# A change to a kernel

A Trainium2 kernel in Tile. Each change is traced through the code before it is run; then its result is given, and at the end why.

## The inputs

From the reference program:

~~~python
D_MODEL = 2048
BATCH = 1
SEQ = 512
DEPTH = 1
CHUNK = 64
N_MIXERS = 4
CONV_KERNEL = 31
LN_EPS = 1e-5
RWKV_HEAD_DIM = 64
RWKV_HEADS = D_MODEL // RWKV_HEAD_DIM
DECAY_LORA = 96
AAA_LORA = 96
GATE_LORA = 256
GN_EPS = 64e-5
SHORT_KERNEL = 3
FOX_HEAD_DIM = 128
FOX_HEADS = D_MODEL // FOX_HEAD_DIM
Q_BLOCK = 128
D_FF = 4 * D_MODEL
RMS_EPS = 1e-6
kernel_name = "hybrid_conformer_rwkv7_shortconv_fox_trunk"
_drawn_inputs = setup_inputs
def setup_inputs(seed: int = 0) -> dict:
    key = jax.random.key(seed)
    ks = iter(jax.random.split(key, 48))
    D = D_MODEL
    nA, nB, nC, nD = (_n_layers_of(m) for m in range(N_MIXERS))
    H, N = RWKV_HEADS, RWKV_HEAD_DIM
    def nrm(shape, scale):
        return jax.random.normal(next(ks), shape, jnp.float32) * scale
    def gain(shape):
        return 1.0 + nrm(shape, 0.02)
    inp = {}
    inp["x"] = nrm((BATCH, SEQ, D), 1.0)
    inp["norm1_g"] = gain((DEPTH, D))
    inp["norm2_g"] = gain((DEPTH, D))
    inp["mlp_w1"] = nrm((DEPTH, D, D_FF), D ** -0.5)
    inp["mlp_w2"] = nrm((DEPTH, D_FF, D), D_FF ** -0.5)
    inp["cc_w_in"] = nrm((nA, D, 2 * D), D ** -0.5)
    inp["cc_b_in"] = nrm((nA, 2 * D), 0.02)
    inp["cc_dw"] = nrm((nA, CONV_KERNEL, D), CONV_KERNEL ** -0.5)
    inp["cc_dw_b"] = nrm((nA, D), 0.02)
    inp["cc_ln_g"] = gain((nA, D))
    inp["cc_ln_b"] = nrm((nA, D), 0.02)
    inp["cc_w_out"] = nrm((nA, D, D), D ** -0.5)
    inp["cc_b_out"] = nrm((nA, D), 0.02)
    inp["rw_mu"] = jax.random.uniform(next(ks), (nB, 6, D), jnp.float32)
    inp["rw_w_rkv"] = nrm((nB, 3, D, D), D ** -0.5)
    inp["rw_w0"] = jax.random.uniform(next(ks), (nB, D), jnp.float32, -6.0, -1.0)
    inp["rw_w1"] = nrm((nB, D, DECAY_LORA), D ** -0.5)
    inp["rw_w2"] = nrm((nB, DECAY_LORA, D), 0.5 * DECAY_LORA ** -0.5)
    inp["rw_a0"] = nrm((nB, D), 0.02)
    inp["rw_a1"] = nrm((nB, D, AAA_LORA), D ** -0.5)
    inp["rw_a2"] = nrm((nB, AAA_LORA, D), AAA_LORA ** -0.5)
    inp["rw_g1"] = nrm((nB, D, GATE_LORA), D ** -0.5)
    inp["rw_g2"] = nrm((nB, GATE_LORA, D), GATE_LORA ** -0.5)
    inp["rw_k_k"] = 0.85 + nrm((nB, D), 0.1)
    inp["rw_k_a"] = 1.0 + nrm((nB, D), 0.1)
    inp["rw_r_k"] = nrm((nB, H, N), 0.1)
    inp["rw_gn_g"] = gain((nB, D))
    inp["rw_gn_b"] = nrm((nB, D), 0.02)
    inp["rw_w_o"] = nrm((nB, D, D), D ** -0.5)
    inp["sc_w_in"] = nrm((nC, D, 3 * D), D ** -0.5)
    inp["sc_conv_w"] = nrm((nC, SHORT_KERNEL, D), SHORT_KERNEL ** -0.5)
    inp["sc_w_out"] = nrm((nC, D, D), D ** -0.5)
    w_qkv = nrm((nD, D, 3 * D), D ** -0.5)
    w_f = nrm((nD, D, FOX_HEADS), 0.1 * D ** -0.5)
    inp["fx_w_qkvf"] = jnp.concatenate([w_qkv, w_f], axis=-1)
    inp["fx_b_f"] = jax.random.uniform(next(ks), (nD, FOX_HEADS), jnp.float32, 1.0, 5.0)
    inp["fx_w_o"] = nrm((nD, D, D), D ** -0.5)
    inp["final_g"] = gain((D,))
    return inp
def setup_inputs(seed=0):
    import zlib
    import numpy as np
    out = dict(_drawn_inputs(seed))
    spreads = {}
    factors = {'norm1_g': 4.382,
     'norm2_g': 3.318,
     'cc_b_in': 4.415,
     'cc_ln_g': 4.163,
     'cc_ln_b': 5.001,
     'cc_b_out': 3.082,
     'final_g': 8.082,
     'cc_dw_b': 6.826}
    for name, (base, spread) in spreads.items():
        noise = np.random.default_rng([zlib.crc32(name.encode()), seed]).standard_normal(out[name].shape)
        drawn = base * np.exp(spread * noise) if base else spread * noise
        out[name] = __import__('jax').numpy.asarray(drawn.astype(out[name].dtype))
    for name, factor in factors.items():
        out[name] = (out[name] * factor).astype(out[name].dtype)
    return out
~~~

## The kernel

This version passes the check below.

~~~python
from contextlib import ExitStack
import numpy as np
import concourse.bacc as bacc
import concourse.bass as bass
import concourse.tile as tile
from concourse import mybir
from concourse._compat import with_exitstack
from concourse.bass_utils import run_bass_kernel_spmd
from concourse.masks import make_identity
F32 = mybir.dt.float32
F32R = mybir.dt.float32r
AF = mybir.ActivationFunctionType
ALU = mybir.AluOpType
PSUM = bass.MemoryType.PSUM
P = 128
T = 512
D = 2048
FF = 8192
NT = D // P
NTOK = T // P
KC = 31
LN_EPS = 1e-5
RMS_EPS = 1e-6
GROUP = 8
NG = FF // P // GROUP
POOL_TAPS = 6
V_G1, V_G2, V_BV, V_BG, V_DWB, V_LNG, V_LNB, V_BOUT = (16 * i for i in range(8))
V_DW = 128
V_END = V_DW + KC * NT
@with_exitstack
def trunk(ctx: ExitStack, tc: tile.TileContext, xT, vec, fg, w_in, w_out, w1, w2a, w2b, out):
    nc = tc.nc
    const = ctx.enter_context(tc.tile_pool(name="const", bufs=1))
    big = ctx.enter_context(tc.tile_pool(name="big", bufs=16))
    wts = ctx.enter_context(tc.tile_pool(name="wts", bufs=4))
    tmp = ctx.enter_context(tc.tile_pool(name="tmp", bufs=2))
    psm = ctx.enter_context(tc.tile_pool(name="psm", bufs=6, space=PSUM))
    psx = ctx.enter_context(tc.tile_pool(name="psx", bufs=2, space=PSUM))
    def bank(tag="mm"):
        return (psm if tag == "mm" else psx).tile([P, 512], F32, tag=tag, name=tag)
    class Stream:
        AHEAD = 4
        def __init__(self, items):
            self.items = items
            self.made = []
        def emit(self):
            src, eng = self.items[len(self.made)]
            raw = wts.tile([P, 1024], F32, tag="raw", name="raw", bufs=4)
            nc.sync.dma_start(out=raw, in_=src)
            hi = wts.tile([P, 1024], F32R, tag="wh", name="wh")
            lo = wts.tile([P, 1024], F32R, tag="wl", name="wl")
            nc.scalar.copy(out=hi, in_=raw)
            eng.tensor_tensor(out=lo, in0=raw, in1=hi.bitcast(F32), op=ALU.subtract)
            self.made.append((hi, lo))
        def get(self, i):
            while len(self.made) < min(i + 1 + self.AHEAD, len(self.items)):
                self.emit()
            return self.made[i]
    items = []
    for j in range(NT):
        items += [(w_in[j, c], nc.gpsimd if j > 1 or c == 3 else nc.vector) for c in range(4)]
    for q in range(4):
        items += [(w_out[q, c], nc.gpsimd) for c in range(8)]
    for g in range(NG):
        items += [(w1[g * GROUP + f, c], nc.gpsimd if c else nc.vector) for f in range(GROUP) for c in range(2)]
        if g < NG - 1:
            items += [(w2a[g, n, c], nc.gpsimd if c % 2 else nc.vector) for n in range(4) for c in range(4)]
        else:
            items += [(w2a[g, n, c], nc.gpsimd if c % 2 else nc.vector) for n in range(4) for c in range(2)]
    stream = Stream(items)
    cursor = [0]
    def chunk():
        got = stream.get(cursor[0])
        cursor[0] += 1
        return got
    v = const.tile([P, V_END], F32, name="v")
    nc.scalar.dma_start(out=v[:, :V_DW], in_=vec[:, :V_DW])
    def col(base, j):
        return v[:, base + j : base + j + 1]
    ident = const.tile([P, P], F32, name="ident")
    ones = const.tile([P, P], F32, name="ones")
    nc.vector.memset(ones, 1.0)
    mean1 = const.tile([P, P], F32, name="mean1")
    nc.vector.memset(mean1, 1.0 / P)
    eps_rms = const.tile([P, 1], F32, name="eps_rms")
    nc.vector.memset(eps_rms, RMS_EPS)
    eps_ln = const.tile([P, 1], F32, name="eps_ln")
    nc.vector.memset(eps_ln, LN_EPS)
    NU = 3
    us = [const.tile([P, KC - 1 + T], F32, name=f"u{i}") for i in range(NU)]
    for u in us:
        nc.vector.memset(u[:, : KC - 1], 0.0)
    def inv_sqrt(var, eps_tile, eps, n):
        s = tmp.tile([P, n], F32, tag="st", name="s", bufs=12)
        nc.scalar.activation(out=s, in_=var, func=AF.Sqrt, bias=eps_tile, scale=1.0)
        y = tmp.tile([P, n], F32, tag="st", name="y", bufs=12)
        nc.vector.reciprocal(out=y, in_=s)
        ve = tmp.tile([P, n], F32, tag="st", name="ve", bufs=12)
        nc.vector.tensor_scalar(out=ve, in0=var, scalar1=eps, scalar2=-0.5, op0=ALU.add, op1=ALU.mult)
        yy = tmp.tile([P, n], F32, tag="st", name="yy", bufs=12)
        nc.vector.tensor_tensor(out=yy, in0=y, in1=y, op=ALU.mult)
        nc.vector.tensor_tensor(out=yy, in0=yy, in1=ve, op=ALU.mult)
        r = tmp.tile([P, n], F32, tag="st", name="r", bufs=12)
        nc.vector.scalar_tensor_tensor(out=r, in0=yy, scalar=1.5, in1=y, op0=ALU.add, op1=ALU.mult)
        return r
    def col_sums(dst, acc):
        for b in range(NTOK):
            nc.tensor.matmul(out=dst[:, b : b + 1], lhsT=acc[:, b * P : (b + 1) * P], rhs=ones[:, 0:1], start=True, stop=True)
    def spread(cols):
        diag = tmp.tile([P, NTOK, P], F32, tag="row", name="diag", bufs=2)
        nc.vector.tensor_tensor(
            out=diag,
            in0=ident.unsqueeze(1).broadcast_to([P, NTOK, P]),
            in1=cols.unsqueeze(2).broadcast_to([P, NTOK, P]),
            op=ALU.mult,
        )
        ps = bank("ax")
        nc.tensor.matmul(out=ps, lhsT=ones, rhs=diag.rearrange("p b t -> p (b t)"), start=True, stop=True)
        return ps
    def split_scaled(src, g, name):
        hi = big.tile([P, T], F32R, tag="hh", name=f"{name}h")
        lo = big.tile([P, T], F32R, tag="hl", name=f"{name}l")
        nc.scalar.activation(out=hi, in_=src, func=AF.Copy, scale=g)
        nc.vector.scalar_tensor_tensor(out=lo, in0=src, scalar=g, in1=hi.bitcast(F32), op0=ALU.mult, op1=ALU.subtract)
        return hi, lo
    def mm3(ps, w, x, first, last):
        (wh, wl), (xh, xl) = w, x
        nc.tensor.matmul(out=ps, lhsT=wh, rhs=xh, start=first, stop=False)
        nc.tensor.matmul(out=ps, lhsT=wh, rhs=xl, start=False, stop=False)
        nc.tensor.matmul(out=ps, lhsT=wl, rhs=xh, start=False, stop=last)
    acc1 = const.tile([P, T], F32, name="acc1")
    acc2 = const.tile([P, T], F32, name="acc2")
    shift = const.tile([P, T], F32, name="shift")
    xt = [big.tile([P, T], F32, tag="xa", name=f"xt{k}") for k in range(NT)]
    h = [None] * NT
    pvg = [None] * NT
    def in_chunk(j, c):
        if c == 0:
            pvg[j] = (bank(), bank())
        wh, wl = chunk()
        for i in range(4):
            k = 4 * c + i
            for o, ps in zip((0, P), pvg[j]):
                sl = slice(i * 2 * P + o, i * 2 * P + o + P)
                mm3(ps, (wh[:, sl], wl[:, sl]), h[k], k == 0, k == NT - 1)
    def gate(j, row=None):
        pv, pg = pvg[j]
        u = us[j % NU]
        if row is not None:
            tv = tmp.tile([P, T], F32, tag="t", name="tv", bufs=4)
            nc.vector.tensor_tensor(out=tv, in0=row, in1=pv, op=ALU.mult)
            tg = tmp.tile([P, T], F32, tag="t", name="tg", bufs=4)
            nc.vector.tensor_tensor(out=tg, in0=row, in1=pg, op=ALU.mult)
            pv, pg = tv, tg
        sig = tmp.tile([P, T], F32, tag="t", name="sig", bufs=4)
        nc.scalar.activation(out=sig, in_=pg, func=AF.Sigmoid, bias=col(V_BG, j))
        if j > 0:
            sums(j - 1)
        nc.vector.scalar_tensor_tensor(out=u[:, KC - 1 :], in0=pv, scalar=col(V_BV, j), in1=sig, op0=ALU.add, op1=ALU.mult)
    def conv(j, pool_taps):
        u = us[j % NU]
        dj = big.tile([P, T], F32, tag="da", name=f"d{j}")
        def tap(k):
            return u[:, k : k + T], v[:, V_DW + j * KC + k : V_DW + j * KC + k + 1]
        pacc = None
        for k in range(pool_taps):
            a, w = tap(k)
            prod = tmp.tile([P, T], F32, tag="prod", name="prod", bufs=3)
            nc.scalar.activation(out=prod, in_=a, func=AF.Copy, scale=w)
            if k == 0:
                if j == 0:
                    first = prod
                    continue
                first = shift
            if pacc is None:
                pacc = tmp.tile([P, T], F32, tag="pacc", name="pacc")
                nc.gpsimd.tensor_tensor(out=pacc, in0=prod, in1=first, op=ALU.subtract if k == 0 else ALU.add)
            else:
                nc.gpsimd.tensor_tensor(out=pacc, in0=pacc, in1=prod, op=ALU.add)
        ca = [bank("ax"), bank("ax")]
        for n, k in enumerate(range(pool_taps, KC)):
            c = ca[n % 2]
            o = c if k < KC - 1 else dj
            a, w = tap(k)
            if n == 0:
                nc.vector.tensor_scalar(out=o, in0=a, scalar1=w, scalar2=col(V_DWB, j), op0=ALU.mult, op1=ALU.add)
            elif n == 1:
                nc.vector.tensor_scalar(out=o, in0=a, scalar1=w, scalar2=None, op0=ALU.mult)
            else:
                nc.vector.scalar_tensor_tensor(out=o, in0=a, scalar=w, in1=c, op0=ALU.mult, op1=ALU.add)
            if k == KC - 4:
                nc.vector.tensor_tensor(out=c, in0=c, in1=pacc, op=ALU.add)
            yield
        d.append(dj)
        nc.vector.tensor_tensor(out=dj, in0=dj, in1=ca[1 - n % 2], op=ALU.add)
    def sums(j):
        dj = d[j]
        if j == 0:
            ps = bank("ax")
            nc.tensor.matmul(out=ps, lhsT=mean1, rhs=dj, start=True, stop=True)
            nc.scalar.copy(out=shift, in_=ps)
            nc.vector.tensor_tensor(out=dj, in0=dj, in1=shift, op=ALU.subtract)
            nc.gpsimd.tensor_copy(out=acc1, in_=dj)
            nc.scalar.activation(out=acc2, in_=dj, func=AF.Square)
        else:
            nc.gpsimd.tensor_tensor(out=acc1, in0=acc1, in1=dj, op=ALU.add)
            sq = tmp.tile([P, T], F32, tag="t", name="sq", bufs=4)
            nc.scalar.activation(out=sq, in_=dj, func=AF.Square)
            nc.gpsimd.tensor_tensor(out=acc2, in0=acc2, in1=sq, op=ALU.add)
    def run(gen):
        for _ in gen:
            pass
    d = []
    for k in range(NT):
        nc.sync.dma_start(out=xt[k], in_=xT[:, k, :])
        if k % 4 == 0:
            stream.emit()
        h[k] = split_scaled(xt[k], col(V_G1, k), "x")
        if k == 0:
            nc.scalar.activation(out=acc1, in_=xt[k], func=AF.Square)
        else:
            sq = tmp.tile([P, T], F32, tag="t", name="sq", bufs=4)
            if k % 2:
                nc.vector.tensor_tensor(out=sq, in0=xt[k], in1=xt[k], op=ALU.mult)
            else:
                nc.scalar.activation(out=sq, in_=xt[k], func=AF.Square)
            nc.gpsimd.tensor_tensor(out=acc1, in0=acc1, in1=sq, op=ALU.add)
    make_identity(nc, ident)
    nc.sync.dma_start(out=v[:, V_DW:], in_=vec[:, V_DW:])
    for c in range(4):
        in_chunk(0, c)
    in_chunk(1, 0)
    st = bank("ax")
    col_sums(st, acc1)
    ms = tmp.tile([P, NTOK], F32, tag="st", name="ms", bufs=12)
    nc.vector.tensor_scalar(out=ms, in0=st[:, :NTOK], scalar1=1.0 / D, scalar2=None, op0=ALU.mult)
    r1 = spread(inv_sqrt(ms, eps_rms, RMS_EPS, NTOK))
    row1 = tmp.tile([P, T], F32, tag="row", name="row1", bufs=2)
    nc.scalar.copy(out=row1, in_=r1)
    for c in range(1, 4):
        in_chunk(1, c)
    gate(0, row1)
    taps0 = conv(0, 2)
    for k in range(NT):
        t = tmp.tile([P, T], F32, tag="t", name="hn", bufs=4)
        (nc.gpsimd if k % 2 else nc.vector).tensor_tensor(out=t, in0=xt[k], in1=row1, op=ALU.mult)
        h[k] = split_scaled(t, col(V_G1, k), "h")
        next(taps0)
    run(taps0)
    gate(1, row1)
    run(conv(1, POOL_TAPS))
    for j in range(2, NT - 1):
        for c in range(4):
            in_chunk(j, c)
        gate(j)
        if j < NT - 2:
            run(conv(j, POOL_TAPS))
    j = NT - 1
    H = T // 2
    PE_TAPS = (9, 9)
    ACT_TAPS = (6, 6)
    diags = tmp.tile([P, max(PE_TAPS), P], F32, tag="dg", name="dg", bufs=1)
    for n in range(max(PE_TAPS)):
        k = KC - 1 - n
        nc.scalar.activation(out=diags[:, n, :], in_=ident, func=AF.Copy, scale=v[:, V_DW + j * KC + k : V_DW + j * KC + k + 1])
    u = us[j % NU]
    dl = big.tile([P, T], F32, tag="da", name="dl")
    held = None
    class Half:
        def __init__(self, s):
            self.s = s
            self.sl = slice(s * H, (s + 1) * H)
            self.nv, self.np = ACT_TAPS[s], PE_TAPS[s]
        def tap(self, k):
            o = self.s * H + k
            return u[:, o : o + H], v[:, V_DW + j * KC + k : V_DW + j * KC + k + 1]
        def project(self, c):
            if c == 0:
                self.pv, self.pg = bank(), bank()
            wh, wl = held[c]
            for i in range(4):
                k = 4 * c + i
                x = (h[k][0][:, self.sl], h[k][1][:, self.sl])
                for o, ps in ((0, self.pv), (P, self.pg)):
                    sl = slice(i * 2 * P + o, i * 2 * P + o + P)
                    mm3(ps[:, :H], (wh[:, sl], wl[:, sl]), x, k == 0, k == NT - 1)
        def gate(self):
            sig = tmp.tile([P, H], F32, tag="t", name="sig", bufs=4)
            nc.scalar.activation(out=sig, in_=self.pg[:, :H], func=AF.Sigmoid, bias=col(V_BG, j))
            nc.vector.scalar_tensor_tensor(out=u[:, KC - 1 + self.s * H : KC - 1 + (self.s + 1) * H], in0=self.pv[:, :H],
                                           scalar=col(V_BV, j), in1=sig, op0=ALU.add, op1=ALU.mult)
        def act_taps(self, lo, hi):
            for k in range(lo, hi):
                a, w = self.tap(k)
                prod = tmp.tile([P, H], F32, tag="prod", name="prod", bufs=3)
                nc.scalar.activation(out=prod, in_=a, func=AF.Copy, scale=w)
                if k == 0:
                    self.pacc = tmp.tile([P, H], F32, tag="pah", name="pah")
                    nc.gpsimd.tensor_tensor(out=self.pacc, in0=prod, in1=shift[:, self.sl], op=ALU.subtract)
                else:
                    nc.gpsimd.tensor_tensor(out=self.pacc, in0=self.pacc, in1=prod, op=ALU.add)
        def pe_taps(self, lo, hi):
            if lo == 0:
                self.pe = bank()
            for n in range(lo, hi):
                nc.tensor.matmul(out=self.pe[:, :H], lhsT=diags[:, n, :], rhs=self.tap(KC - 1 - n)[0], start=n == 0, stop=n == self.np - 1)
        def dve_taps(self):
            dj = dl[:, self.sl]
            ca = [bank("ax")[:, :H], dj]
            end = KC - self.np
            for n, k in enumerate(range(self.nv, end)):
                c = ca[n % 2]
                a, w = self.tap(k)
                o = c
                if n == 0:
                    nc.vector.tensor_scalar(out=o, in0=a, scalar1=w, scalar2=col(V_DWB, j), op0=ALU.mult, op1=ALU.add)
                elif n == 1:
                    nc.vector.tensor_scalar(out=o, in0=a, scalar1=w, scalar2=None, op0=ALU.mult)
                else:
                    nc.vector.scalar_tensor_tensor(out=o, in0=a, scalar=w, in1=c, op0=ALU.mult, op1=ALU.add)
                yield
            nc.vector.tensor_tensor(out=dj, in0=dj, in1=ca[0], op=ALU.add)
            yield
            nc.vector.tensor_tensor(out=dj, in0=dj, in1=self.pacc, op=ALU.add)
            yield
            nc.vector.tensor_tensor(out=dj, in0=dj, in1=self.pe[:, :H], op=ALU.add)
        def cols(self, base, src, first, last):
            for b in range(2):
                o = b * P + (self.s * H if src.shape[-1] == T else 0)
                nc.tensor.matmul(out=self.st[:, base + b : base + b + 1], lhsT=src[:, o : o + P], rhs=ones[:, 0:1],
                                 start=first and b == 0, stop=last and b == 1)
        def base_sums(self):
            self.st = bank()
            self.cols(0, acc1, True, False)
            self.cols(2, acc2, False, False)
        def square(self):
            self.sq = tmp.tile([P, H], F32, tag="t", name="sq", bufs=4)
            nc.scalar.activation(out=self.sq, in_=dl[:, self.sl], func=AF.Square)
        def small(self, name):
            return tmp.tile([P, 2], F32, tag="st", name=name, bufs=12)
        def moments(self):
            m2 = tmp.tile([P, 4], F32, tag="st", name="m2", bufs=12)
            nc.vector.tensor_scalar(out=m2, in0=self.st[:, :4], scalar1=1.0 / D, scalar2=None, op0=ALU.mult)
            self.m, e2 = m2[:, :2], m2[:, 2:]
            var = self.small("var")
            nc.vector.tensor_tensor(out=var, in0=self.m, in1=self.m, op=ALU.mult)
            nc.vector.tensor_tensor(out=var, in0=e2, in1=var, op=ALU.subtract)
            self.var = self.small("var")
            nc.vector.tensor_scalar(out=self.var, in0=var, scalar1=0.0, scalar2=LN_EPS, op0=ALU.max, op1=ALU.add)
            self.root = self.small("root")
            nc.scalar.activation(out=self.root, in_=self.var, func=AF.Sqrt)
        def diag(self, cols):
            dg = tmp.tile([P, 2, P], F32, tag="row", name="diag", bufs=2)
            nc.vector.tensor_tensor(out=dg, in0=ident.unsqueeze(1).broadcast_to([P, 2, P]),
                                    in1=cols.unsqueeze(2).broadcast_to([P, 2, P]), op=ALU.mult)
            return dg
        def rstd(self):
            y = self.small("y")
            nc.vector.reciprocal(out=y, in_=self.root)
            yy = self.small("yy")
            nc.vector.tensor_tensor(out=yy, in0=y, in1=y, op=ALU.mult)
            nc.vector.scalar_tensor_tensor(out=yy, in0=yy, scalar=-0.5, in1=self.var, op0=ALU.mult, op1=ALU.mult)
            r = self.small("r")
            nc.vector.scalar_tensor_tensor(out=r, in0=yy, scalar=1.5, in1=y, op0=ALU.add, op1=ALU.mult)
            return r
        def put(self, i, dg):
            if i == 0:
                self.rows = bank("ax")
            nc.tensor.matmul(out=self.rows[:, i * H : (i + 1) * H], lhsT=ones, rhs=dg.rearrange("p b t -> p (b t)"), start=True, stop=True)
    vs = []
    def norm(k, halves, lo_eng):
        if len(vs) == k:
            vs.append((big.tile([P, T], F32R, tag="hh", name="vh"), big.tile([P, T], F32R, tag="hl", name="vl")))
        hi, lo = vs[k]
        for f, op in ((0, ALU.subtract), (1, ALU.mult)):
            for x in halves:
                nc.vector.tensor_tensor(out=d[k][:, x.sl], in0=d[k][:, x.sl], in1=x.rows[:, f * H : (f + 1) * H], op=op)
        sl = slice(halves[0].sl.start, halves[-1].sl.stop)
        vj = tmp.tile([P, sl.stop - sl.start], F32, tag="t", name="vj", bufs=4)
        nc.scalar.activation(out=vj, in_=d[k][:, sl], func=AF.Silu, scale=col(V_LNG, k), bias=col(V_LNB, k))
        nc.scalar.copy(out=hi[:, sl], in_=vj)
        lo_eng.tensor_tensor(out=lo[:, sl], in0=vj, in1=hi[:, sl].bitcast(F32), op=ALU.subtract)
    def out_mm(ps, w, k, sl, first):
        wh, wl = w
        hi, lo = vs[k]
        for a, x in ((wh, hi), (wl, hi), (wh, lo)):
            for n in range(4):
                wsl = slice((k % 2) * 512 + n * P, (k % 2) * 512 + (n + 1) * P)
                nc.tensor.matmul(out=ps[n][:, sl], lhsT=a[:, wsl], rhs=x[:, sl], start=first and a is wh and x is hi, stop=k == NT - 1 and x is lo)
    full = slice(0, T)
    with tc.manual_schedule():
        stream.AHEAD = 0
        held = [chunk() for _ in range(4)]
        A, B = Half(0), Half(1)
        c14 = conv(NT - 2, POOL_TAPS)
        for c in range(4):
            A.project(c)
        for _ in range(15):
            next(c14)
        A.gate()
        A.act_taps(0, A.nv)
        run(c14)
        for c in range(4):
            B.project(c)
        sums(NT - 2)
        stream.emit()
        stream.emit()
        ta, tb = A.dve_taps(), B.dve_taps()
        for _ in range(5):
            next(ta)
        B.gate()
        B.act_taps(0, 5)
        A.pe_taps(0, 4)
        A.base_sums()
        A.pe_taps(4, A.np)
        B.pe_taps(0, 4)
        run(ta)
        d.append(dl)
        A.square()
        A.cols(0, dl, False, False)
        B.pe_taps(4, 5)
        A.cols(2, A.sq, False, True)
        B.act_taps(5, B.nv)
        for _ in range(3):
            next(tb)
        A.moments()
        dgm = A.diag(A.m)
        A.put(0, dgm)
        B.base_sums()
        dgr = A.diag(A.rstd())
        A.put(1, dgr)
        B.pe_taps(5, B.np)
        norm(0, (A,), nc.vector)
        for k in range(1, 8):
            norm(k, (A,), nc.gpsimd if k % 2 else nc.vector)
            for _ in range(3):
                next(tb, None)
            if k == 1:
                stream.emit()
            if k == 3:
                stream.emit()
        run(tb)
        wq = [chunk() for _ in range(4)]
        ps = [bank() for _ in range(4)]
        for k in range(8):
            out_mm(ps, wq[k // 2], k, A.sl, k == 0)
        B.square()
        B.cols(0, dl, False, False)
        B.cols(2, B.sq, False, True)
        B.moments()
        dgm = B.diag(B.m)
        B.put(0, dgm)
        dgr = B.diag(B.rstd())
        B.put(1, dgr)
        for k in range(8):
            norm(k, (B,), nc.gpsimd if k % 2 else nc.vector)
            out_mm(ps, wq[k // 2], k, B.sl, False)
            if k % 2:
                stream.emit()
        for k in range(8, NT):
            norm(k, (A, B), nc.vector)
    stream.AHEAD = 4
    h2 = [None] * NT
    for q in range(4):
        if q:
            ps = [bank() for _ in range(4)]
        for c in range(0 if q else 4, 8):
            w = chunk()
            for k in (2 * c, 2 * c + 1):
                out_mm(ps, w, k, full, k == 0)
        for n in range(4):
            j = 4 * q + n
            nc.vector.scalar_tensor_tensor(out=xt[j], in0=ps[n], scalar=col(V_BOUT, j), in1=xt[j], op0=ALU.add, op1=ALU.add)
            if j == 0:
                nc.scalar.activation(out=acc1, in_=xt[j], func=AF.Square)
            else:
                sq = tmp.tile([P, T], F32, tag="t", name="sq", bufs=4)
                nc.scalar.activation(out=sq, in_=xt[j], func=AF.Square)
                nc.gpsimd.tensor_tensor(out=acc1, in0=acc1, in1=sq, op=ALU.add)
    for j in range(NT):
        h2[j] = split_scaled(xt[j], col(V_G2, j), "y")
    acc = []
    row2 = None
    for g in range(NG):
        a = []
        for f in range(GROUP):
            ps = bank()
            for c in range(2):
                wh, wl = chunk()
                for i in range(8):
                    k = 8 * c + i
                    sl = slice(i * P, (i + 1) * P)
                    mm3(ps, (wh[:, sl], wl[:, sl]), h2[k], k == 0, k == NT - 1)
            if row2 is None:
                st = bank("ax")
                col_sums(st, acc1)
                ms = tmp.tile([P, NTOK], F32, tag="st", name="ms", bufs=12)
                nc.vector.tensor_scalar(out=ms, in0=st[:, :NTOK], scalar1=1.0 / D, scalar2=None, op0=ALU.mult)
                r2 = spread(inv_sqrt(ms, eps_rms, RMS_EPS, NTOK))
                row2 = shift
                nc.scalar.copy(out=row2, in_=r2)
            t = tmp.tile([P, T], F32, tag="t", name="relu", bufs=4)
            nc.vector.scalar_tensor_tensor(out=t, in0=ps, scalar=0.0, in1=row2, op0=ALU.max, op1=ALU.mult)
            if g == 0 and f == 0:
                for b in range(NTOK):
                    for n in range(4):
                        x2 = big.tile([P, 512], F32, tag="da", name=f"x2_{b}_{n}")
                        pt = bank("ax")
                        for i in range(4):
                            nc.tensor.transpose(out=pt[:, i * P : (i + 1) * P], in_=xt[4 * n + i][:, b * P : (b + 1) * P], identity=ident)
                        nc.scalar.copy(out=x2, in_=pt)
                        acc.append(x2)
            sq = tmp.tile([P, T], F32, tag="t", name="sq", bufs=4)
            nc.scalar.activation(out=sq, in_=t, func=AF.Square)
            hi = big.tile([P, T], F32R, tag="xa", name="ah")
            lo = big.tile([P, T], F32R, tag="xa", name="al")
            nc.scalar.copy(out=hi, in_=sq)
            nc.vector.tensor_tensor(out=lo, in0=sq, in1=hi.bitcast(F32), op=ALU.subtract)
            a.append((hi, lo))
        last = g == NG - 1
        nk = GROUP // 2 if last else GROUP
        if last:
            wl2 = [[None] * 4 for _ in range(4)]
            for kk in range(4):
                for n in range(4):
                    raw = wts.tile([P, 1024], F32, tag="raw", name="raw", bufs=4)
                    nc.sync.dma_start(out=raw[:, :512], in_=w2b[kk, n])
                    hi = big.tile([P, 512], F32R, tag="hh", name="w2h")
                    lo = big.tile([P, 512], F32R, tag="hl", name="w2l")
                    nc.scalar.copy(out=hi, in_=raw[:, :512])
                    (nc.gpsimd if n % 2 else nc.vector).tensor_tensor(out=lo, in0=raw[:, :512], in1=hi.bitcast(F32), op=ALU.subtract)
                    wl2[kk][n] = (hi, lo)
        for n in range(4):
            ps = [bank() for _ in range(NTOK)]
            for c in range(nk // 2):
                wh, wl = chunk()
                for i in range(2):
                    k = 2 * c + i
                    for b in range(NTOK):
                        bl = slice(b * P, (b + 1) * P)
                        sl = slice(i * 512, (i + 1) * 512)
                        mm3(ps[b], (a[k][0][:, bl], a[k][1][:, bl]), (wh[:, sl], wl[:, sl]), k == 0, k == nk - 1)
            for b in range(NTOK):
                x2 = acc[b * 4 + n]
                nc.vector.tensor_tensor(out=x2, in0=x2, in1=ps[b], op=ALU.add)
    fgt = []
    for i in range(2):
        t = wts.tile([P, 1024], F32, tag="raw", name="fgt", bufs=4)
        nc.scalar.dma_start(out=t, in_=fg[i * 1024 : (i + 1) * 1024].partition_broadcast(P))
        fgt += [t[:, :512], t[:, 512:]]
    for b in range(NTOK):
        bl = slice(b * P, (b + 1) * P)
        ss = tmp.tile([P, 4], F32, tag="st", name="ss", bufs=12)
        outs = []
        for n in range(4):
            ps = bank()
            for kk in range(4):
                ak = a[4 + kk]
                mm3(ps, (ak[0][:, bl], ak[1][:, bl]), wl2[kk][n], kk == 0, kk == 3)
            x3 = acc[b * 4 + n]
            nc.vector.tensor_tensor(out=x3, in0=x3, in1=ps, op=ALU.add)
            sq = tmp.tile([P, T], F32, tag="t", name="sq", bufs=4)
            nc.scalar.activation(out=sq, in_=x3, func=AF.Square, accum_out=ss[:, n : n + 1])
            nc.vector.tensor_tensor(out=x3, in0=x3, in1=fgt[n], op=ALU.mult)
        ms = tmp.tile([P, 1], F32, tag="st", name="ms1", bufs=12)
        nc.vector.tensor_reduce(out=ms, in_=ss, axis=mybir.AxisListType.X, op=ALU.add)
        nc.vector.tensor_scalar(out=ms, in0=ms, scalar1=1.0 / D, scalar2=None, op0=ALU.mult)
        r = inv_sqrt(ms, eps_rms, RMS_EPS, 1)
        for n in range(4):
            x3 = acc[b * 4 + n]
            if n % 2:
                nc.scalar.activation(out=x3, in_=x3, func=AF.Copy, scale=r)
            else:
                nc.vector.tensor_scalar(out=x3, in0=x3, scalar1=r, scalar2=None, op0=ALU.mult)
            nc.sync.dma_start(out=out[bl, n * 512 : (n + 1) * 512], in_=x3)
def _c(a):
    return np.ascontiguousarray(a)
def kernel(x, norm1_g, norm2_g, mlp_w1, mlp_w2, cc_w_in, cc_b_in, cc_dw, cc_dw_b, cc_ln_g, cc_ln_b,
           cc_w_out, cc_b_out, final_g, **unused):
    x, norm1_g, norm2_g, mlp_w1, mlp_w2, cc_w_in, cc_b_in, cc_dw, cc_dw_b, cc_ln_g, cc_ln_b, cc_w_out, cc_b_out, final_g = (
        np.asarray(a) for a in (x, norm1_g, norm2_g, mlp_w1, mlp_w2, cc_w_in, cc_b_in, cc_dw, cc_dw_b, cc_ln_g, cc_ln_b,
                                cc_w_out, cc_b_out, final_g))
    def cols(a):
        return a.reshape(NT, P).T
    arrays = {}
    arrays["xT"] = _c(x[0].T.reshape(NT, P, T).transpose(1, 0, 2))
    dw = cc_dw[0].T.reshape(NT, P, KC).transpose(1, 0, 2).reshape(P, NT * KC)
    arrays["vec"] = _c(np.concatenate([
        cols(norm1_g[0]), cols(norm2_g[0]), cols(cc_b_in[0, :D]), cols(cc_b_in[0, D:]), cols(cc_dw_b[0]),
        cols(cc_ln_g[0]), cols(cc_ln_b[0]), cols(cc_b_out[0]), dw], axis=1))
    arrays["fg"] = _c(final_g)
    wi = cc_w_in[0].reshape(4, 4, P, 2, NT, P)
    arrays["w_in"] = _c(wi.transpose(4, 0, 2, 1, 3, 5).reshape(NT, 4, P, 1024))
    wo = cc_w_out[0].reshape(8, 2, P, 4, 512)
    arrays["w_out"] = _c(wo.transpose(3, 0, 2, 1, 4).reshape(4, 8, P, 1024))
    a1 = mlp_w1[0].reshape(2, 8, P, FF // P, P)
    arrays["w1"] = _c(a1.transpose(3, 0, 2, 1, 4).reshape(FF // P, 2, P, 1024))
    a2 = mlp_w2[0].reshape(NG, 4, 2, P, 4, 512)
    arrays["w2a"] = _c(a2.transpose(0, 4, 1, 3, 2, 5).reshape(NG, 4, 4, P, 1024))
    arrays["w2b"] = _c(mlp_w2[0][-4 * P:].reshape(4, P, 4, 512).transpose(0, 2, 1, 3))
    nc = bacc.Bacc("TRN2", target_bir_lowering=False, num_devices=1, dynamic_dma_scratch_size=1024)
    args = [nc.dram_tensor(f"in_{n}", a.shape, mybir.dt.from_np(a.dtype), kind="ExternalInput").ap() for n, a in arrays.items()]
    out = nc.dram_tensor("out_0", (T, D), F32, kind="ExternalOutput").ap()
    with tile.TileContext(nc) as tc:
        trunk(tc, *args, out)
    r = run_bass_kernel_spmd(nc, [{f"in_{n}": a for n, a in arrays.items()}], core_ids=[0])
    return r.results[0]["out_0"].reshape(1, T, D)
~~~

## The check

Each version is built for the chip and then run in the instruction-level simulator with its race detector on. The run must end, and the outputs must be finite and agree with the reference within bounds. A version can fail by a data race, a semaphore race, a deadlock, NaN or inf, wrong values, a read of memory that it has not written, or a refusal by the build. The simulator fills memory that was never written with NaN and refuses most reads of bytes that still belong to an earlier tile. Tile gives a tile its slot at its first write; tiles of one tag take their slots in the order in which the code first writes them, while other ready work may be reordered; a deadlock over slots is found when the kernel is built.

## Change 1, to the kernel above

~~~diff
--- before.py
+++ after.py
@@ -257,8 +257,8 @@
             run(conv(j, POOL_TAPS))
     j = NT - 1
     H = T // 2
-    PE_TAPS = (9, 9)
-    ACT_TAPS = (6, 6)
+    PE_TAPS = (12, 10)
+    ACT_TAPS = (8, 10)
     diags = tmp.tile([P, max(PE_TAPS), P], F32, tag="dg", name="dg", bufs=1)
     for n in range(max(PE_TAPS)):
         k = KC - 1 - n
@@ -314,15 +314,16 @@
                 o = c
                 if n == 0:
                     nc.vector.tensor_scalar(out=o, in0=a, scalar1=w, scalar2=col(V_DWB, j), op0=ALU.mult, op1=ALU.add)
-                elif n == 1:
+                elif n == 1 and self.s:
                     nc.vector.tensor_scalar(out=o, in0=a, scalar1=w, scalar2=None, op0=ALU.mult)
                 else:
-                    nc.vector.scalar_tensor_tensor(out=o, in0=a, scalar=w, in1=c, op0=ALU.mult, op1=ALU.add)
+                    nc.vector.scalar_tensor_tensor(out=o, in0=a, scalar=w, in1=self.pacc if n == 1 else c, op0=ALU.mult, op1=ALU.add)
                 yield
             nc.vector.tensor_tensor(out=dj, in0=dj, in1=ca[0], op=ALU.add)
             yield
-            nc.vector.tensor_tensor(out=dj, in0=dj, in1=self.pacc, op=ALU.add)
-            yield
+            if self.s:
+                nc.vector.tensor_tensor(out=dj, in0=dj, in1=self.pacc, op=ALU.add)
+                yield
             nc.vector.tensor_tensor(out=dj, in0=dj, in1=self.pe[:, :H], op=ALU.add)
         def cols(self, base, src, first, last):
             for b in range(2):
@@ -349,11 +350,6 @@
             nc.vector.tensor_scalar(out=self.var, in0=var, scalar1=0.0, scalar2=LN_EPS, op0=ALU.max, op1=ALU.add)
             self.root = self.small("root")
             nc.scalar.activation(out=self.root, in_=self.var, func=AF.Sqrt)
-        def diag(self, cols):
-            dg = tmp.tile([P, 2, P], F32, tag="row", name="diag", bufs=2)
-            nc.vector.tensor_tensor(out=dg, in0=ident.unsqueeze(1).broadcast_to([P, 2, P]),
-                                    in1=cols.unsqueeze(2).broadcast_to([P, 2, P]), op=ALU.mult)
-            return dg
         def rstd(self):
             y = self.small("y")
             nc.vector.reciprocal(out=y, in_=self.root)
@@ -363,23 +359,48 @@
             r = self.small("r")
             nc.vector.scalar_tensor_tensor(out=r, in0=yy, scalar=1.5, in1=y, op0=ALU.add, op1=ALU.mult)
             return r
-        def put(self, i, dg):
+        def put(self, i, cols):
             if i == 0:
                 self.rows = bank("ax")
-            nc.tensor.matmul(out=self.rows[:, i * H : (i + 1) * H], lhsT=ones, rhs=dg.rearrange("p b t -> p (b t)"), start=True, stop=True)
+            for b in range(2):
+                o = i * H + b * P
+                nc.tensor.matmul(out=self.rows[:, o : o + P], lhsT=cols[:, b : b + 1].broadcast_to([P, P]), rhs=ident, start=True, stop=True)
+            if i == 0:
+                self.mean = tmp.tile([P, H], F32, tag="row", name="mean", bufs=2)
+                nc.scalar.copy(out=self.mean, in_=self.rows[:, :H])
     vs = []
-    def norm(k, halves, lo_eng):
-        if len(vs) == k:
-            vs.append((big.tile([P, T], F32R, tag="hh", name="vh"), big.tile([P, T], F32R, tag="hl", name="vl")))
-        hi, lo = vs[k]
-        for f, op in ((0, ALU.subtract), (1, ALU.mult)):
-            for x in halves:
-                nc.vector.tensor_tensor(out=d[k][:, x.sl], in0=d[k][:, x.sl], in1=x.rows[:, f * H : (f + 1) * H], op=op)
-        sl = slice(halves[0].sl.start, halves[-1].sl.stop)
-        vj = tmp.tile([P, sl.stop - sl.start], F32, tag="t", name="vj", bufs=4)
-        nc.scalar.activation(out=vj, in_=d[k][:, sl], func=AF.Silu, scale=col(V_LNG, k), bias=col(V_LNB, k))
-        nc.scalar.copy(out=hi[:, sl], in_=vj)
-        lo_eng.tensor_tensor(out=lo[:, sl], in0=vj, in1=hi[:, sl].bitcast(F32), op=ALU.subtract)
+    class Norm:
+        def __init__(self, k, halves, lo_eng):
+            if len(vs) == k:
+                vs.append((big.tile([P, T], F32R, tag="hh", name="vh"), big.tile([P, T], F32R, tag="hl", name="vl")))
+            self.k, self.halves, self.lo_eng = k, halves, lo_eng
+            sl = slice(halves[0].sl.start, halves[-1].sl.stop)
+            self.hi, self.lo = (x[:, sl] for x in vs[k])
+            self.d = d[k][:, sl]
+        def centre(self):
+            for x in self.halves:
+                dx = d[self.k][:, x.sl]
+                nc.vector.tensor_tensor(out=dx, in0=dx, in1=x.mean, op=ALU.subtract)
+        def scale(self):
+            for x in self.halves:
+                dx = d[self.k][:, x.sl]
+                nc.vector.tensor_tensor(out=dx, in0=dx, in1=x.rows[:, H:], op=ALU.mult)
+            self.v = tmp.tile([P, H * len(self.halves)], F32, tag="t", name="vj", bufs=4)
+            nc.scalar.activation(out=self.v, in_=self.d, func=AF.Silu, scale=col(V_LNG, self.k), bias=col(V_LNB, self.k))
+            nc.scalar.copy(out=self.hi, in_=self.v)
+        def rest(self):
+            self.lo_eng.tensor_tensor(out=self.lo, in0=self.v, in1=self.hi.bitcast(F32), op=ALU.subtract)
+    def pipeline(norms, between):
+        for i, x in enumerate(norms):
+            if i == 0:
+                x.centre()
+            if i + 1 < len(norms):
+                norms[i + 1].centre()
+            x.scale()
+            if i:
+                norms[i - 1].rest()
+            between(i)
+        x.rest()
     def out_mm(ps, w, k, sl, first):
         wh, wl = w
         hi, lo = vs[k]
@@ -402,43 +423,37 @@
         run(c14)
         for c in range(4):
             B.project(c)
+        ta, tb = A.dve_taps(), B.dve_taps()
+        for _ in range(4):
+            next(ta)
+        B.gate()
         sums(NT - 2)
         stream.emit()
         stream.emit()
-        ta, tb = A.dve_taps(), B.dve_taps()
-        for _ in range(5):
-            next(ta)
-        B.gate()
         B.act_taps(0, 5)
-        A.pe_taps(0, 4)
+        A.pe_taps(0, A.np)
         A.base_sums()
-        A.pe_taps(4, A.np)
-        B.pe_taps(0, 4)
+        B.pe_taps(0, 5)
         run(ta)
         d.append(dl)
         A.square()
         A.cols(0, dl, False, False)
-        B.pe_taps(4, 5)
         A.cols(2, A.sq, False, True)
         B.act_taps(5, B.nv)
         for _ in range(3):
             next(tb)
         A.moments()
-        dgm = A.diag(A.m)
-        A.put(0, dgm)
+        A.put(0, A.m)
+        B.pe_taps(5, 7)
+        A.put(1, A.rstd())
         B.base_sums()
-        dgr = A.diag(A.rstd())
-        A.put(1, dgr)
-        B.pe_taps(5, B.np)
-        norm(0, (A,), nc.vector)
-        for k in range(1, 8):
-            norm(k, (A,), nc.gpsimd if k % 2 else nc.vector)
-            for _ in range(3):
+        B.pe_taps(7, B.np)
+        def between_a(i):
+            for _ in range(2):
                 next(tb, None)
-            if k == 1:
+            if i in (2, 4):
                 stream.emit()
-            if k == 3:
-                stream.emit()
+        pipeline([Norm(k, (A,), nc.gpsimd if k > 1 else nc.vector) for k in range(8)], between_a)
         run(tb)
         wq = [chunk() for _ in range(4)]
         ps = [bank() for _ in range(4)]
@@ -448,17 +463,14 @@
         B.cols(0, dl, False, False)
         B.cols(2, B.sq, False, True)
         B.moments()
-        dgm = B.diag(B.m)
-        B.put(0, dgm)
-        dgr = B.diag(B.rstd())
-        B.put(1, dgr)
-        for k in range(8):
-            norm(k, (B,), nc.gpsimd if k % 2 else nc.vector)
-            out_mm(ps, wq[k // 2], k, B.sl, False)
-            if k % 2:
-                stream.emit()
-        for k in range(8, NT):
-            norm(k, (A, B), nc.vector)
+        B.put(0, B.m)
+        B.put(1, B.rstd())
+        def between_b(i):
+            if i < 8:
+                out_mm(ps, wq[i // 2], i, B.sl, False)
+                if i % 2:
+                    stream.emit()
+        pipeline([Norm(k, (B,) if k < 8 else (A, B), nc.gpsimd if k % 2 else nc.vector) for k in range(NT)], between_b)
     stream.AHEAD = 4
     h2 = [None] * NT
     for q in range(4):
~~~

### Trace

1. Hunks, in order.
- `PE_TAPS = (12, 10)`, `ACT_TAPS = (8, 10)`: tap ranges; tile `dg` grows to [P,12,P].
- `dve_taps`: for half A, n == 1 takes `self.pacc` as `in1`, and the later `pacc` add is dropped.
- `diag` method removed.
- `put` takes columns, issues two matmuls into the "ax" bank `rows`, and copies the mean to a "row" tile.
- `norm` becomes class `Norm` (`centre`, `scale`, `rest`) driven by `pipeline(norms, between)`; tags "hh", "hl", "t".
- Schedule: `sums(NT - 2)` and two emits move after `B.gate()`; PE taps are regrouped; `between_a` and `between_b` carry the interleaved work.

2. Space. `dg` goes from 4608 to 6144 bytes per partition. With 32-byte padding:
- const: v 2496, ident/ones/mean1 1536, eps 64, three u of 2176 = 6528, acc1/acc2/shift 6144: 16768.
- big: four tags (xa, hh, hl, da) × 16 × 2048 = 131072.
- wts: 3 tags × 4 × 4096 = 49152.
- tmp: st 384, row 4096, t 8192, prod 6144, pacc 4096, pah 2048, dg 6144: 31104.

The total is 228096. The limit is about 229376 − 1024 of DMA scratch = 228352, so at most 256 bytes remain. It fits on these figures; any small reservation of the builder is not shown.

3. Tap coverage. A: ACT 0..7, DVE 8..18, PE k = 30−n for n = 0..11, so 30..19. B: ACT 0..9, DVE 10..20, PE 30..21. Every tap appears once. `diags` fills n = 0..11, and `stop` falls on n = 11 and n = 9.

4. `dve_taps`, half A: 11 taps. n = 0 writes the bank with bias; n = 1 writes `dj` as a·w + pacc, so no unwritten `dj` is read; n = 2 reads the bank; n = 10 ends in the bank. Then `dj + ca[0]`, then `+ pe`. `A.pacc` is complete in program order from `A.act_taps(0, A.nv)`, before the first `next(ta)`. Half B keeps the old form, and its pacc is finished by `B.act_taps(5, B.nv)`. Closed.

5. Does `B.gate` disturb A's taps? It writes u columns 286..541; A's taps read at most 30..285. B's taps start at 256 and come after both gates. Closed.

6. PSUM. The "mm" first writes run A.pv, A.pg, B.pv, B.pg, A.pe, A.st, B.pe, B.st, ps[0..3], in six slots. B.pe and B.st take the slots of A.pv and A.pg, free after `A.gate`. ps takes those of B.pv, B.pg, A.pe and A.st, all read out earlier in the code. "ax": A's tap bank, B's tap bank, A.rows (A's bank is done after `run(ta)`), B.rows (B's bank is done after `run(tb)`). No cycle.

7. `put`: `lhsT=cols[:, b : b + 1].broadcast_to([P, P])`, `rhs=ident`. out[m,n] = Σ_k cols[k,b]·ident[k,n] = cols[n,b], the required row, on all partitions. Both operands are fp32 in SBUF with 128 partitions and the output is 128 columns of one bank. Each matmul has start and stop; the Trainium skill says `first_mm` clears bits over the bank and leaves the data, so the other columns survive. The stationary step 0 has no stated prohibition in the skill; that does not prove the operand legal, but its layout has nothing else unusual. `mean` reads `rows[:, :H]` after both b matmuls. The "row" slots held the spread diag and row1, both finished.

8. Moved `sums(NT - 2)`: d14 exists after `run(c14)`, and `A.base_sums` still follows it. "t" first writes become sig A, sig B, sq, A.sq, with all readers issued soon after. Stream: 64 chunks held, 2 emits after `B.gate`, 2 more at i = 2 and i = 4, giving 68, which matches `wq`. `tb` has 13 yields; 3 plus 2 per trip exhaust it within the eight trips. Closed.

9. `pipeline` by hand for half A. i = 0: centre 0, centre 1, scale 0 (writes hi 0), no rest, between. i = 1: centre 2, scale 1, then `norms[i - 1].rest()` writes lo 0. i = 7: scale 7, rest 6, between; after the loop `x.rest()` writes lo 7. `between_a` never touches `vs`, and `out_mm` over A.sl follows the whole pipeline. Every A half of hi and lo is written first. Closed.

10. The same loop with `between_b`, whose trip i runs `out_mm(ps, wq[i // 2], i, B.sl, False)`. Is lo of index i written by then? At i = 0: centre 0, centre 1, `x.scale()` writes `hi[:, 256:512]` of vs[0]; `if i:` is false; then `between(0)` issues `out_mm` for k = 0. There `hi, lo = vs[k]`, and the third operand pair is `(wh, lo)` with `rhs=x[:, sl]`, so the PE reads `lo[:, 256:512]` of vs[0]. The only writer of those columns is `self.lo_eng.tensor_tensor(out=self.lo, ...)` in `rest`, issued for index 0 at i = 1, after the read. At i = 3, rest 2 runs and then k = 3 is read. At i = 7, rest 6 runs and k = 7 is read; rest 7 comes at i = 8. Every one of the eight trips reads one rest too early.

11. Could Tile move the read behind the write? Dependencies follow the traced access order: a read traced before a write makes the write wait for the read. The block is also under `tc.manual_schedule()`. So the write waits, and the matmul reads what is there.

12. What is there? vl of k = 0 got its "hl" slot at its first write, in pipeline A, columns 0..255 only. Columns 256..511 of that slot still hold bytes of an "hl" tile from `h`, the low part of the split input, as all 16 "hl" slots belonged to h. The replaced code called the full `norm(k, (B,), ...)`, including the lo subtract, before `out_mm`, so this read is new. The values are finite, but the simulator refuses a read of bytes still belonging to an earlier tile.

13. Remaining places. For k ≥ 8 `between_b` does nothing, and `out_mm` over `full` comes after the pipeline's last `x.rest()`. Emits at i = 1, 3, 5, 7 reuse `wq` slots after the last use of each. Nothing further.

14. Weighing. The space margin of at most 256 bytes and the step-0 stationary operand are possible build refusals only. The early read of `lo[:, B.sl]` in step 10 happens on every schedule, at k = 0 first. Wrong values would be the result only if the read were let through, and the missing lo correction would then be replaced by stale data. The forecast is a refused read of another tile's bytes.

Verdict before the run: it reads memory that it has not written, or goes out of bounds (chance of passing: 3 in 100).

### Result

The version read memory that it had not written, or went out of bounds.

~~~text
RuntimeError: Attempt to read data for sbuf tensor vl_3423 (id: 518) accessed memory that's potentially conflicting with
  - hl_542 (line 122, id: 130)
~~~

## Trying a fix

Step 10 found this fault: in `between_b`, `out_mm` reads B's half of each `lo` before `rest` writes it. In the message, `vl_3423` is such a `lo`, and `hl_542` of line 122 is the low-part tile of `split_scaled` that step 12 placed in its slot.

~~~diff
--- before.py
+++ after.py
@@ -467,7 +467,8 @@
         B.put(1, B.rstd())
         def between_b(i):
-            if i < 8:
-                out_mm(ps, wq[i // 2], i, B.sl, False)
-                if i % 2:
+            if 0 < i <= 8:
+                k = i - 1
+                out_mm(ps, wq[k // 2], k, B.sl, False)
+                if k % 2:
                     stream.emit()
         pipeline([Norm(k, (B,) if k < 8 else (A, B), nc.gpsimd if k % 2 else nc.vector) for k in range(NT)], between_b)
~~~

Trip i now multiplies index i − 1, whose `rest` precedes `between(i)`. Trips 1 to 8 cover indices 0 to 7 once each, and trip 8 exists because the list has 16 norms. The four emits still follow the last use of each `wq` chunk, now at trips 2, 4, 6 and 8. No tile is added, so space is unchanged. The remaining risk is a wrong value that the refused read hid. Chance of passing: 93 in 100.

The patched version passed the check.

The run confirms that indices 0 to 7 now read B's `lo` half after its `rest`, and that no value outside the check's bounds lay behind the refused read; nothing was run on a chip. The patch cures the fault. It issues `out_mm` and the emits one trip later, and keeps the change's pipelining. By the code, not run, issuing `rest` of the same trip before `between(i)` would also remove the early read, but it would take back the delayed `rest`.

## Why change 1 failed

The deciding rule is the checker's refusal to read bytes of an earlier tile, and Tile takes its dependencies from the code's order: a read traced before a write is not held back for that write. Before the change, one call of `norm` issued the lo subtract ahead of `out_mm`, which protected these lines.

On a chip, not run, the code's order would multiply `wh` by stale low parts of `h`, so it would be harmed; the size of the error is not run.

The trace in hindsight. Step 10 decided the case, and step 12 named the earlier owner of the bytes, which the message confirms.

The recounted space is 16768 + 131072 + 49152 + 31104 = 228096 bytes, 256 under the limit that step 2 took. Step 2 left a builder reservation open; the result settles it for the build, since the simulator ran. The step-0 `lhsT` of step 7 was also an open doubt: the build accepted it, and the patched version keeps it and passes in the simulator, which settles nothing about the chip. Neither of the two possible refusals in step 14 occurred.

To carry over. When a loop is software-pipelined so that one stage of an item runs a trip later, check that each callback in the loop reads only operands whose writing stage has already been issued, and run the first trip by hand for every operand it reads.
